# A change to a kernel

A Trainium2 kernel in Tile for eight cores. Each change is traced through the code before it is run; then its result is given, and at the end why.

## The inputs

From the reference program:

~~~python
D_MODEL = 1024
BATCH = 1
SEQ = 1024
DEPTH = 2
GRID_W = 64
CTX_LEN = 256
N_MIXERS = 2
EPS = 1e-6
D_RNN = 1024
RG_BLOCKS = 8
RG_BLOCK = D_RNN // RG_BLOCKS
CONV_W = 4
CONV_LEFT = 2
RG_C = 8.0
DA_HEADS = 8
DA_HEAD_DIM = D_MODEL // DA_HEADS // 2
ROPE_THETA = 10000.0
Q_BLOCK = 128
N_EXPERTS = 32
N_GROUPS = 4
EXPERTS_PER_GROUP = N_EXPERTS // N_GROUPS
TOP_K = 2
D_EXPERT = 512
MOE_BLOCK = 128
kernel_name = 'hybrid_rglru_diffattn_groupmoe_block'
_drawn_inputs = setup_float32
def setup_float32(seed: int = 0) -> dict:
    key = jax.random.key(0)
    ks = iter(jax.random.split(key, 40))
    f32 = jnp.float32
    nrm = lambda shape, sc: jax.random.normal(next(ks), shape, f32) * sc
    n_rg = (DEPTH + N_MIXERS - 1) // N_MIXERS
    n_da = DEPTH // N_MIXERS
    D = D_MODEL
    a8 = jax.random.uniform(next(ks), (n_rg, 2, D_RNN), f32, 0.9, 0.999)
    p = a8 ** (1.0 / RG_C)
    rg_lambda = jnp.log(p) - jnp.log1p(-p)
    return {
        'x': nrm((BATCH, SEQ, D), 1.0),
        'c': nrm((BATCH, D), 1.0),
        'ctx': nrm((BATCH, CTX_LEN, D), 1.0),
        'c_ctx': nrm((D,), 1.0),
        'w_mod': nrm((DEPTH, D, 6 * D), 0.5 * D ** -0.5),
        'b_mod': nrm((DEPTH, 6 * D), 0.02),
        'norm1_g': 1.0 + nrm((DEPTH, D), 0.05),
        'norm2_g': 1.0 + nrm((DEPTH, D), 0.05),
        'rg_w_in': nrm((n_rg, D, 2 * D_RNN), D ** -0.5),
        'rg_conv_w': nrm((n_rg, CONV_W, D_RNN), CONV_W ** -0.5),
        'rg_conv_b': nrm((n_rg, D_RNN), 0.02),
        'rg_gate_a_w': nrm((n_rg, 2, RG_BLOCKS, RG_BLOCK, RG_BLOCK), RG_BLOCK ** -0.5),
        'rg_gate_a_b': nrm((n_rg, 2, D_RNN), 0.02),
        'rg_gate_x_w': nrm((n_rg, 2, RG_BLOCKS, RG_BLOCK, RG_BLOCK), RG_BLOCK ** -0.5),
        'rg_gate_x_b': nrm((n_rg, 2, D_RNN), 0.02),
        'rg_lambda': rg_lambda,
        'rg_w_out': nrm((n_rg, D_RNN, D), D_RNN ** -0.5),
        'da_w_qkv': nrm((n_da, D, 3 * D), D ** -0.5),
        'da_lambda': nrm((n_da, 4, DA_HEAD_DIM), 0.1),
        'da_subln_g': 1.0 + nrm((n_da, 2 * DA_HEAD_DIM), 0.05),
        'da_w_o': nrm((n_da, D, D), D ** -0.5),
        'router_w': nrm((D, N_EXPERTS), D ** -0.5),
        'router_bias': nrm((N_EXPERTS,), 0.01),
        'moe_w_gate': nrm((DEPTH, N_EXPERTS, D, D_EXPERT), D ** -0.5),
        'moe_w_up': nrm((DEPTH, N_EXPERTS, D, D_EXPERT), D ** -0.5),
        'moe_w_down': nrm((DEPTH, N_EXPERTS, D_EXPERT, D), D_EXPERT ** -0.5),
        'final_g': 1.0 + nrm((D,), 0.05),
    }
def setup_float32(seed=0):
    import zlib
    import numpy as np
    out = dict(_drawn_inputs(seed))
    spreads = {}
    factors = {'rg_gate_a_b': 6.961, 'rg_gate_x_b': 4.724, 'da_subln_g': 4.146}
    for name, (base, spread) in spreads.items():
        noise = np.random.default_rng([zlib.crc32(name.encode()), seed]).standard_normal(out[name].shape)
        drawn = base * np.exp(spread * noise) if base else spread * noise
        out[name] = __import__('jax').numpy.asarray(drawn.astype(out[name].dtype))
    for name, factor in factors.items():
        out[name] = (out[name] * factor).astype(out[name].dtype)
    return out
def setup_inputs():
    return {k: jnp.asarray(v).astype(jnp.bfloat16) for k, v in setup_float32(0).items()}
~~~

## The kernel

This version passes the check below. Parts that the changes do not touch are left out, as marked.

~~~python
import math
import numpy as np
import ml_dtypes
import concourse.bass as bass
from concourse import mybir
BF = mybir.dt.bfloat16
F = mybir.dt.float32
HF = mybir.dt.float16
U32 = mybir.dt.uint32
I32 = mybir.dt.int32
A = mybir.ActivationFunctionType
O = mybir.AluOpType
X = mybir.AxisListType.X
RG = [list(range(8))]
R8 = ("core_a", "core_b", "hbm")
EPS = 1e-6
NB = 4
WS = 128 * NB - 1
NBX = 2
WX = 128 * NBX - 1
NW = 1 + -(-(1280 - WS) // WX)
def input_shard_spec():
    return {
        "w_mod": (None, None, R8),
        "b_mod": (None, R8),
        "rg_conv_w": (None, None, R8),
        "rg_conv_b": (None, R8),
        "rg_gate_a_w": (None, None, R8, None, None),
        "rg_gate_x_w": (None, None, R8, None, None),
        "rg_gate_a_b": (None, None, R8),
        "rg_gate_x_b": (None, None, R8),
        "rg_lambda": (None, None, R8),
    }
def rope_np():
    t = np.arange(1024)
    inv = 1.0 / (10000.0 ** (np.arange(16, dtype=np.float32) / 16))
    ang = np.stack([t // 64, t % 64], -1).astype(np.float32)[:, :, None] * inv
    ang = np.broadcast_to(ang[:, :, None, :], (1024, 2, 2, 16)).reshape(1024, 64)
    c, s = np.cos(ang).T, np.sin(ang).T
    cs = np.concatenate([np.concatenate([c, c], 0), np.concatenate([s, s], 0)], 1)
    rot = np.zeros((128, 128), np.float32)
    for d in range(128):
        b, o = d // 32, d % 32
        if o < 16:
            rot[b * 32 + o + 16, d] = -1.0
        else:
            rot[b * 32 + o - 16, d] = 1.0
    return cs, rot
def kernel(tc, ins, outs):
    nc = tc.nc
    pid = nc.partition_id()
    bf = ml_dtypes.bfloat16
    V, S, G, T = nc.vector, nc.scalar, nc.gpsimd, nc.tensor
    ident_np = np.eye(128, dtype=np.float32)
    tri_np = np.triu(np.ones((128, 128), np.float32))
    cs_np, rot_np = rope_np()
    cb = nc.inline_tensor(np.concatenate([ident_np, tri_np, np.ones((128, 128), np.float32), rot_np], 1).astype(bf), name="cbf")
    cf = nc.inline_tensor(ident_np, name="cidf")
    ccs = nc.inline_tensor(cs_np.astype(bf), name="crope")
    p_i = np.arange(128, dtype=np.float32)
    cols = [np.stack([r * 160 + p_i, np.ones(128)], 1) for r in range(8)]
    cols += [np.stack([(g * 4 + p_i // 32) * 160 + 128 + p_i % 32, np.ones(128)], 1) for g in range(2)]
    cols += [np.stack([r * 128 + p_i, np.ones(128)], 1) for r in range(8)]
    sh_np = np.zeros((128, 224), np.float32)
    sh_np[np.arange(32), 96 + np.arange(32)] = 1.0
    ch_np = np.concatenate([np.broadcast_to(np.where(np.arange(512) < WS, np.arange(1, 513), -1).astype(np.float32)[None], (128, 512))] + cols + [sh_np], 1)
    chf = nc.inline_tensor(ch_np.astype(np.float16), name="chf")
    cm_np = np.zeros((128, 128), np.float32)
    cm_np[:, 0:32] = np.arange(32)[None]
    cm_np[:, 86] = EPS
    cm_np[:, 87] = 1.0
    cm_np[:, 99] = -0.5
    cm_np[:, 101:100 + NW] = (WS + np.arange(NW - 1) * WX)[None]
    cm_np[0:32, 88] = 1.0
    cmf = nc.inline_tensor(cm_np, name="cmf")
    oz_np = np.zeros((64, 1280), np.float32)
    oz_np[0] = 1.0
    ozc = nc.inline_tensor(oz_np.astype(bf), name="ozc")
    htab = [nc.dram_tensor("htab0", [1280, 1024], BF), nc.dram_tensor("htab1", [1024, 1024], BF)]
    yt_ = [nc.dram_tensor("ytab%d" % h, [1280, 512], BF) for h in range(2)]
    ytab = [[t_[:] for t_ in yt_], [t_[0:1024, :] for t_ in yt_]]
    def exch(outap, inap, kind, pat):
        with tc.collective(replica_groups=RG, shared_outs=[outap], sems=1) as cc:
            inc = cc.remote_dma_broadcast_einops(outap, inap, remote_sem=cc.sems[0], **{kind: pat})
            cc.wait_inc(cc.sems[0], inc, acquire=[outap])
    def pools(stack, **kw):
        g = tc.tile_pool(**kw)
        p = g.__enter__()
        stack.append(g)
        return p
    st = []
    P = pools(st, name="P", bufs=1)
    cbt = P.tile([128, 512], BF, name="cbt")
    nc.sync.dma_start(out=cbt[:], in_=cb[:])
    identb, trib, onesb, rotb = (cbt[:, i * 128:(i + 1) * 128] for i in range(4))
    identf = P.tile([128, 128], F, name="identf")
    ch = P.tile([128, 772], HF, name="ch")
    dmy = P.tile([128, 2], F, name="dmy")
    cm = P.tile([128, 128], F, name="cm")
    iota512 = ch[:, 0:512]
    shf = ch[:, 548:772]
    iota32 = cm[:, 0:32]
    epst = cm[:, 86:87]
    vecT = P.tile([128, 96], F, name="vecT")
    mod = [P.tile([128, 48, 2], F, name="mod%d" % l) for l in range(2)]
    xo = P.tile([128, 8, 160], F, name="xo")
    rw = P.tile([128, 8, 32], BF, name="rw")
    rbias = P.tile([128, 32], BF, name="rbias")
    W0s, E_s = [], []
    EE_s = []
    EE = pools(EE_s, name="EE", bufs=1)
    Ep = pools(E_s, name="E", bufs=1, side="right")
    EPs = []
    PS = pools(EPs, name="PSE", bufs=2, space=bass.MemoryType.PSUM)
    EN = mybir.EngineType
    rows = Ep.tile([28, 128], BF, name="rows")
    rows2 = Ep.tile([53, 128], BF, name="rows2")
    onesf = Ep.tile([128, 128], F, name="onesf")
    upad = Ep.tile([128, 1286], BF, name="upad")
# ... lines 120 to 122 left out
    lv = Ep.tile([128, 4, 64], BF, name="lv")
    wmod = [EE.tile([128, 8, 768], BF, name="wmod", bufs=2) for _ in range(2)]
    xT = Ep.tile([128, 8, 1280], BF, name="xT", tag="xT")
    ssq = Ep.tile([128, 10], F, name="ssq")
    win = Ep.tile([128, 8, 256], BF, name="win")
    gw = Ep.tile([128, 4, 128], BF, name="gw")
    wout = Ep.tile([128, 8, 1024], BF, name="wout")
    zr = Ep.tile([128, 512], BF, name="zr")
    G.memset(zr[:], 0.0)
    xt_ = {}
    def load_mod(l):
        nc.sync.dma_start(out=wmod[l][:], in_=ins["w_mod"][l].rearrange("(k p) f -> p k f", p=128))
    def load_win(h):
        nc.sync.dma_start(out=win[:, :, h * 128:h * 128 + 128], in_=ins["rg_w_in"][0].rearrange("(k p) f -> p k f", p=128)[:, :, bass.ds(pid * 128 + 1024 * h, 128)])
    def load_x(t):
        xt_[t] = EE.tile([128, 1024], BF, name="xt", bufs=8)
        nc.sync.dma_start(out=xt_[t][:], in_=ins["x"][0, t * 128:(t + 1) * 128, :] if t < 8 else ins["ctx"][0, (t - 8) * 128:(t - 7) * 128, :])
    def proc_x(t, act):
        tp = PS.tile([128, 8, 128], BF, name="tpx", tag="tp")
        for k in range(8):
            T.transpose(tp[:, k, :], xt_[t][:, k * 128:(k + 1) * 128], identb)
        V.tensor_copy(xT[:, :, t * 128:(t + 1) * 128], tp[:])
        sq = EE.tile([128, 1024], BF, name="sq", bufs=2)
        if act:
            S.activation(sq[:], xt_[t][:], A.Square, accum_out=ssq[:, t:t + 1])
        else:
            V.scalar_tensor_tensor(sq[:], xt_[t][:], 1.0, xt_[t][:], op0=O.mult, op1=O.mult, accum_out=ssq[:, t:t + 1])
    CH = [(0, 512), (512, 512), (1024, 256)]
# ... lines 151 to 170 left out
    S.dma_start(out=lv[:], in_=ins["da_lambda"][:].broadcast_to([128, 4, 64]))
    S.dma_start(out=cm[:], in_=cmf[:])
    S.dma_start(out=identf[:], in_=cf[:])
    for t in (8, 9, 0, 1):
# ... lines 175 to 185 left out
    vps = PS.tile([128, 28], BF, name="vps", tag="tp")
# ... lines 187 to 192 left out
    sc_f = Ep.tile([128, 16], F, name="sc_f")
    S.activation(sc_f[:], cv, A.Silu)
    hl = Ep.tile([128, 8, 4], BF, name="hl")
# ... lines 196 to 199 left out
    sp4 = Ep.tile([128, 6], F, name="sp4")
    ls, sgl = vecT[:, 82:86], vecT[:, 86:87]
    vps2 = PS.tile([128, 53], BF, name="vps2", tag="tp")
# ... lines 203 to 205 left out
    lp = Ep.tile([128, 2, 64], F, name="lp")
    V.tensor_tensor(lp[:, 0], lv[:, 0], lv[:, 1], op=O.mult)
    V.tensor_tensor(lp[:, 1], lv[:, 2], lv[:, 3], op=O.mult)
    V.tensor_reduce(ls[:, 0:2], lp[:], axis=X, op=O.add)
    S.activation(sp4[:, 0:2], lamT, A.Exp, scale=-1.0)
    S.activation(ls[:, 0:2], ls[:, 0:2], A.Exp)
    S.activation(sp4[:, 0:2], sp4[:, 0:2], A.Ln, bias=1.0)
    gabh = Ep.tile([128, 4], F, name="gabh")
    V.tensor_scalar(gabh[:, 0:2], gab, 0.5, None, op0=O.mult)
    V.tensor_scalar(gabh[:, 2:4], gxb, 0.5, None, op0=O.mult)
    dg = Ep.tile([128, 4, 128], BF, name="dg")
# ... lines 217 to 219 left out
    def adaln(l):
        mp = PS.tile([128, 12, 2, 2], F, name="mp", tag="mm", bufs=4)
        for q in range(6):
            for k in range(8):
                T.matmul(mp[:, q].rearrange("p a b -> p (a b)"), wmod[l][:, k, q * 128:(q + 1) * 128], hl[:, k, :], start=(k == 0), stop=(k == 7))
        mown = Ep.tile([128, 6, 2], F, name="mown", bufs=2)
        V.tensor_tensor(mown[:], mp[:, 0:6, 0, :], bmodT[:, l * 6:(l + 1) * 6].unsqueeze(2).broadcast_to([128, 6, 2]), op=O.add)
        V.tensor_tensor(mown[:], mown[:], mp[:, 0:6, 1, :], op=O.add)
        exch(mod[l][:].rearrange("p (r q) c -> p r (q c)", r=8), mown[:].rearrange("p q c -> p (q c)"), "repeat", "R p f -> S p R f")
    def mv(l, m, cond):
        return mod[l][:, m * 8:(m + 1) * 8, cond]
    def gsc(pool, l, m, gv, cond, nm):
        t = pool.tile([128, 8], F, name=nm)
        V.scalar_tensor_tensor(t[:], mv(l, m, cond), 1.0, gv[:, l * 8:(l + 1) * 8], op0=O.add, op1=O.mult)
        return t
# ... lines 235 to 256 left out
    wsc = [Ep.tile([128, 8, 256], BF, name="wsc%d" % c, tag="wsc%d" % c) for c in range(2)]
    shl = Ep.tile([128, 8, 4], BF, name="shl")
# ... lines 259 to 270 left out
    rsc = Ep.tile([128, 10], F, name="rsc")
# ... lines 272 to 275 left out
    rstd = Ep.tile([128, 1280], F, name="rstd", tag="rq")
    dgr = EE.tile([128, 10, 128], F, name="dgr")
    bp = PS.tile([128, 2, 4], F, name="bp", tag="bp", bufs=1)
    bia0 = Ep.tile([128, 2, 2], F, name="bia0")
    bia = Ep.tile([128, 2, 2], F, name="bia")
    def shift_bias(yu):
        for k in range(8):
            T.matmul(bp[:, yu, :], win[:, k, yu * 128:(yu + 1) * 128], shl[:, k, :], start=(k == 0), stop=(k == 7))
        V.tensor_copy(bia0[:, yu], bp[:, yu, 0:2])
        V.tensor_tensor(bia[:, yu], bia0[:, yu], bp[:, yu, 2:4], op=O.add)
    def diag_rstd(ci):
        o, n = CH[ci]
        t0, tn = o // 128, n // 128
        V.tensor_tensor(dgr[:, t0:t0 + tn], identf[:].unsqueeze(1).broadcast_to([128, tn, 128]), rsc[:, t0:t0 + tn].unsqueeze(2).broadcast_to([128, tn, 128]), op=O.mult)
    def row_rstd(ci):
        o, n = CH[ci]
        t0, tn = o // 128, n // 128
        rp = PS.tile([128, 512], F, name="rps", tag="tp")
        T.matmul(rp[:, 0:n], onesf[:], dgr[:, t0:t0 + tn].rearrange("p t c -> p (t c)"), start=True, stop=True)
        S.copy(rstd[:, o:o + n], rp[:, 0:n])
    uoff = [2, 514, 1029]
    ysb = Ep.tile([128, 1280], F, name="ysb")
    def proj(yu, ci):
        o, n = CH[ci]
        c = 1 if ci == 2 else 0
        mp = PS.tile([128, 512], F, name="yups", tag="mm", bufs=4)
        for k in range(8):
            T.matmul(mp[:, 0:n], wsc[c][:, k, yu * 128:(yu + 1) * 128], xT[:, k, o:o + n], start=(k == 0), stop=(k == 7))
        return mp
    def unnorm(yu, ci, mp):
        o, n = CH[ci]
        c = 1 if ci == 2 else 0
        V.tensor_tensor(ysb[:, o:o + n], mp[:, 0:n], rstd[:, o:o + n], op=O.mult)
        if yu:
            S.activation(upad[:, uoff[ci]:uoff[ci] + n], ysb[:, o:o + n], A.Identity, bias=bia[:, 1, c:c + 1])
    uc = Ep.tile([128, 1280], BF, name="uc")
    def conv(ci):
        o, n = CH[ci]
        mp = PS.tile([128, 512], F, name="cps", tag="mm", bufs=4)
        for k in range(4):
            a = uoff[ci] - 2 + k
            T.matmul(mp[:, 0:n], dg[:, k, :], upad[:, a:a + n], start=(k == 0), stop=(k == 3))
        S.activation(uc[:, o:o + n], mp[:, 0:n], A.Identity, bias=convb)
# ... lines 319 to 341 left out
    wg0 = W0.tile([128, 4, 8, 512], BF, name="wg0")
    wu0 = W0.tile([128, 4, 8, 512], BF, name="wu0")
    wd0 = W0.tile([128, 4, 4, 1024], BF, name="wd0")
    def load_w(w, j, l, src):
        return nc.sync.dma_start(out=w[:, j], in_=src[l, bass.ds(pid + 8 * j, 1)].rearrange("o (k p) f -> p (o k) f", p=128))
    wl = []
    def chain(i):
        if len(wl) >= 2:
            tc.add_manual_dep(i.ins, wl[-2].ins.name, mybir.DependencyInfo(mybir.DependencyClass.Sync, mybir.DependencyReason.DATA), reason="at most two large loads in flight")
        wl.append(i)
# ... lines 352 to 358 left out
    trs = [None, Ep.tile([128, 1280], F, name="tr1")]
    tis = [Ep.tile([128, 1280], F, name="ti%d" % d) for d in range(2)]
    ats = [None, Ep.tile([128, 1280], F, name="at1")]
    def gate(gi, d, tt):
        for ci in ((2, 0, 1), (2, 1, 0))[d]:
            o, n = CH[ci]
            mp = PS.tile([128, 512], F, name="gps", tag="mm", bufs=4)
            T.matmul(mp[:, 0:n], gw[:, gi * 2 + d, :], uc[:, o:o + n], start=True, stop=True)
            S.activation(tt[:, o:o + n], mp[:, 0:n], A.Tanh, bias=gabh[:, gi * 2 + d:gi * 2 + d + 1], scale=0.5)
    def decay(d):
        S.activation(ats[d][:], trs[d][:], A.Exp, bias=sp4[:, 4 + d:5 + d], scale=sp4[:, 4 + d:5 + d])
        S.activation(trs[d][:], trs[d][:], A.Tanh, bias=sp4[:, 2 + d:3 + d], scale=sp4[:, 2 + d:3 + d])
    def gated(d):
        V.scalar_tensor_tensor(tis[d][:], tis[d][:], 1.0, uc[:], op0=O.add, op1=O.mult)
# ... lines 373 to 376 left out
    big = Ep.tile([128, 4, 1280], F, name="hbig", tag="xT")
# ... lines 378 to 388 left out
    zT = Ep.tile([128, 8, 160], BF, name="zT", tag="wsc0")
    yg = Ep.tile([128, 1280], BF, name="yg", tag="rq")
# ... lines 391 to 408 left out
    for i, (o, n) in enumerate(parts):
        V.tensor_tensor_scan(h0[:, o:o + n], at[:, o:o + n], b[:, o:o + n], prev, O.mult, O.add)
        prev = h0[:, o + n - 1:o + n]
        E_ = V if i == 2 else G
# ... lines 413 to 416 left out
    zo = Ep.tile([128, 8, 160], BF, name="zo", tag="wsc1")
    def warm(psp, tag, bufs, w, r, cnt, wp=None):
        if wp is None:
            wp = psp.tile([128, 512], F, name="warm", tag=tag, bufs=bufs)
        n_ = int(np.prod(r.shape[1:]))
        o_ = wp[:, 0:n_] if len(r.shape) == 2 else wp[:, 0:n_].rearrange("p (a b) -> p a b", b=r.shape[-1])
        for _ in range(cnt):
            T.matmul(o_, w, r, start=True, stop=True)
    warm(PS, "mm", 4, onesb, zT[:, 4:7].rearrange("p s t -> p (s t)"), 9)
    front.__exit__(None, None, None)
    exch(zo[:], zT[:], "rearrange", "R p S f -> S p R f")
    SEG = [(0, 128, 0), (128, 32, 1)]
    wqkv = P.tile([128, 8, 3, 128], BF, name="wqkv")
    rope = P.tile([128, 2, 1024], BF, name="rope")
    def mid0(t):
        for w in (wqkv[0:1, 0, 0, 0:1], rope[0:1, 0, 0:1]):
            G.tensor_copy(w, t)
        for i in range(3):
            nc.sync.dma_start(out=wqkv[:, :, i, :], in_=ins["da_w_qkv"][0].rearrange("(k p) f -> p k f", p=128)[:, :, bass.ds(pid * 128 + 1024 * i, 128)])
        nc.sync.dma_start(out=rope[:], in_=ccs[:].rearrange("p (a t) -> p a t", a=2))
    def residual(op_fn, l, m, segs, pool, psp, tag, bufs, pre, nxt=None):
        n = segs[-1][0] + segs[-1][1]
        rp = psp.tile([128, 160], F, name="rp", tag=tag, bufs=bufs)
# ... lines 440 to 443 left out
        for kk in range(10):
            if kk < 8:
                op = op_fn(kk)
            if kk >= 2:
                T.matmul(rp[:, 0:n], onesb, sqs[kk - 2][:, 0:n], start=(kk == 2), stop=(kk == 9))
            if kk < 8:
                for (o, nn, c) in segs:
                    V.scalar_tensor_tensor(xo[:, kk, o:o + nn], op[:, o:o + nn], mv(l, m, c)[:, kk:kk + 1], xo[:, kk, o:o + nn], op0=O.mult, op1=O.add)
                sqs.append(pool.tile([128, 160], BF, name="rsq", bufs=4))
                S.activation(sqs[kk][:, 0:n], xo[:, kk, 0:n], A.Square)
        order.__exit__(None, None, None)
        rs = P.tile([128, 160], F, name="rs", bufs=1)
        S.activation(rs[:, 0:n], rp[:, 0:n], A.Sqrt, bias=epst, scale=1.0 / 1024)
        ri = P.tile([128, 160], F, name="ri", bufs=1)
# ... lines 458 to 461 left out
    def mm_out(w, z, n, psp, tag, bufs):
        def fn(kk):
            op = psp.tile([128, 160], F, name="ops", tag=tag[kk % len(tag)], bufs=bufs)
            for k in range(8):
                T.matmul(op[:, 0:n], w[:, k, kk * 128:(kk + 1) * 128], z[:, k, 0:n], start=(k == 0), stop=(k == 7))
            return op
        return fn
    def normmod(pool, rs, l, mshift, gv, segs, h):
        n = segs[-1][0] + segs[-1][1]
        t1 = pool.tile([128, 8, 160], F, name="nm_t1", tag="nm_t1")
# ... lines 472 to 486 left out
    def last(comb, pool, psp, pre):
        ft = pool.tile([128, 8, 128], BF, name="ft", tag="sgm0")
        fr = pool.tile([128, 2, 512], BF, name="fr", tag="sgm1")
        fall = pool.tile([128, 2, 8, 512], BF, name="fall", tag="hT")
        fst = pool.tile([128, 2], F, name="fst")
        frs = pool.tile([128, 2], BF, name="frs")
        falls = pool.tile([128, 8, 2], BF, name="falls")
        rst = pool.tile([128, 8], F, name="rst")
        S.activation(dmy[:, 0:1], pre, A.Sqrt, bias=epst, scale=0.0)
        with tc.collective(replica_groups=RG, shared_outs=[fall[:], falls[:]], sems=3) as cc:
            rp = psp.tile([128, 160], F, name="rp", tag="up0")
            incs = [None] * 3
            for kk in range(8):
# ... lines 500 to 503 left out
                sq = pool.tile([128, 128], BF, name="fsq", bufs=2)
                S.activation(sq[:], xo[:, kk, 0:128], A.Square)
                T.matmul(rp[:, 0:1], sq[:], onesb[:, 0:1], start=(kk == 0), stop=(kk == 7))
                if kk % 4 == 0:
                    tp = psp.tile([128, 512], BF, name="ftp", tag="up1")
# ... lines 509 to 531 left out
    def moe(l, rs, wg, wu, wd, side, mid=None):
# ... lines 533 to 539 left out
        M = pools(ms, name="M%d" % l, bufs=1, side=side)
        PM = pools(ms, name="PM%d" % l, bufs=1, space=bass.MemoryType.PSUM)
        gps = [PM.tile([128, 512], F, name="gp%d" % i) for i in range(2)]
        ups = [PM.tile([128, 512], F, name="up%d" % i) for i in range(2)]
        yps = [PM.tile([128, 512], F, name="yq%d" % i) for i in range(2)]
        M2 = pools(m2s, name="MA%d" % l, bufs=1, side=side)
        h2 = M2.tile([128, 8, 160], F, name="h2f")
        h2b = M2.tile([128, 8, 128 * ns], BF, name="h2b")
        h2l = M2.tile([128, 8, 128 * ns], BF, name="h2l")
# ... lines 549 to 556 left out
        rowsb = M2.tile([128, 2, 1024], BF, name="rowsb")
        for si, (o, nn, c) in reversed(list(enumerate(segs))):
            tp = PM.tile([128, 8, 128], BF, name="tpr", tag="ty", bufs=2)
# ... lines 560 to 562 left out
        infa = M.tile([128, 8, 96], BF, name="infa")
        nw = ns + 1
        tab = htab[l][:].rearrange("(r t) f -> r t f", r=8)
        lg = PM.tile([128, 2, 32], F, name="lg", tag="ty", bufs=2)
        sg = M.tile([128, 2, 32], F, name="sg")
        ss = M.tile([128, 2, 32], F, name="ss")
        g8 = M.tile([128, 2, 4, 8], F, name="g8")
        gs4 = M.tile([128, 2, 4], F, name="gs4")
        gm = M.tile([128, 2], F, name="gm")
        m8 = M.tile([128, 2, 8], F, name="m8")
        e8 = M.tile([128, 2, 8], U32, name="e8")
        e8f = M.tile([128, 2, 2], F, name="e8f")
        oh = M.tile([128, 2, 2, 32], F, name="oh")
        msk = M.tile([128, 2, 32], BF, name="msk")
        info = M.tile([128, 3, 32], BF, name="info")
        with tc.collective(replica_groups=RG, shared_outs=[htab[l][:], infa[:]], sems=ns + 2) as cc:
            incs = [None, None]
            def send(si, f0, f1, sem):
                o, nn, c = segs[si]
                return cc.remote_dma_broadcast_einops(tab[:, o:o + nn, f0:f1], rowsb[0:nn, si, f0:f1], remote_sem=sem, repeat="R p f -> S R p f")
# ... lines 583 to 594 left out
            V.tensor_tensor(gs4[:, w_], g8[:, w_, :, 0], g8[:, w_, :, 1], op=O.add)
            V.tensor_reduce(gm[:, w_], gs4[:, w_], axis=X, op=O.max)
            V.tensor_tensor(gs4[:, w_], gs4[:, w_], gm[:, w_].unsqueeze(2).broadcast_to([128, ns, 4]), op=O.is_lt)
            V.scalar_tensor_tensor(ss[:, w_].rearrange("p s (g e) -> p (s g) e", g=4), gs4[:, w_].rearrange("p s g -> p (s g)").unsqueeze(2).broadcast_to([128, 4 * ns, 8]),
                                   -1e30, ss[:, w_].rearrange("p s (g e) -> p (s g) e", g=4), op0=O.mult, op1=O.add)
# ... lines 600 to 607 left out
            if ctx:
                V.scalar_tensor_tensor(msk[:, 1], oh[:, 1, 0], 1.0, oh[:, 1, 1], op0=O.mult, op1=O.add)
                V.tensor_scalar(msk[:, 1], msk[:, 1], cm[:, 88:89], None, op0=O.mult)
            cps = PM.tile([128, 3, 32], F, name="cps", tag="ty", bufs=2)
            T.matmul(cps[:, 0, :], trib, msk[:, 0, :], start=True, stop=True)
            T.matmul(cps[:, ns, :], onesb, msk[:, 0, :], start=True, stop=not ctx)
            if ctx:
                T.matmul(cps[:, ns, :], onesb, msk[:, 1, :], start=False, stop=True)
                T.matmul(cps[:, 1, :], onesb, msk[:, 0, :], start=True, stop=False)
                T.matmul(cps[:, 1, :], trib, msk[:, 1, :], start=False, stop=True)
            V.tensor_tensor(info[:, w_], cps[:, w_], msk[:, w_], op=O.mult)
# ... lines 619 to 629 left out
        w32 = M.tile([128, 2, 32], F, name="w32")
        w8 = M.tile([128, 2, 8], F, name="w8")
        w8b = M.tile([128, 2, 8], BF, name="w8b")
        wsum = M.tile([128, 2], F, name="wsum")
        V.tensor_tensor(w32[:, w_], oh[:, w_, 0], oh[:, w_, 1], op=O.add)
        V.tensor_tensor(w32[:, w_], w32[:, w_], sg[:, w_], op=O.mult)
        for si in range(ns):
            V.tensor_reduce(w8[:, si], w32[:, si].rearrange("p (g c) -> p c g", c=8), axis=X, op=O.add)
        V.tensor_reduce(wsum[:, w_], w8[:, w_], axis=X, op=O.add)
        V.reciprocal(wsum[:, w_], wsum[:, w_])
        V.tensor_tensor(w8b[:, w_], w8[:, w_], wsum[:, w_].unsqueeze(2).broadcast_to([128, ns, 8]), op=O.mult)
        ordered = tc.manual_schedule(engines={mybir.EngineType.DVE, mybir.EngineType.PE})
        ordered.__enter__()
        sel = M.tile([128, 8, nw, 4], F, name="sel")
        V.tensor_copy(sel[:], infa[:, :, 0:32 * nw].rearrange("p r (w j c) -> p r w j c", w=nw, c=8)[:, :, :, :, bass.ds(pid, 1)].rearrange("p r w j o -> p r w (j o)"))
        cnt = M.tile([128, 4, 8], F, name="cnt")
        V.tensor_copy(cnt[:], sel[:, :, ns, :].rearrange("p r j -> p j r"))
        inc = M.tile([128, 4, 8], F, name="inc")
        V.tensor_tensor_scan(inc[:].rearrange("p j r -> p (j r)"), cm[:, 87:88].broadcast_to([128, 32]), cnt[:].rearrange("p j r -> p (j r)"), 0.0, O.mult, O.add)
        exc = M.tile([128, 8, 4], F, name="exc")
        V.tensor_tensor(exc[:], inc[:].rearrange("p j r -> p r j"), cnt[:].rearrange("p j r -> p r j"), op=O.subtract)
        code = sel[:, :, 0:ns, :]
        pos = M.tile([128, nt, 4], F, name="pos")
        V.tensor_tensor(pos[:].rearrange("p (r w) j -> p r w j", w=ns), code, exc[:].unsqueeze(2).broadcast_to([128, 8, ns, 4]), op=O.add)
        pj = M.tile([128, nt, 4], F, name="pj")
        V.scalar_tensor_tensor(pj[:].rearrange("p (r w) j -> p r (w j)", w=ns), code.rearrange("p r w j -> p r (w j)"), 0.5, pos[:].rearrange("p (r w) j -> p r (w j)", w=ns), op0=O.is_gt, op1=O.mult)
        nt2 = 10 if ctx else 8
        def pack(src, nm):
            col = M.tile([128, nt2], F, name=nm)
            sv = src[:].rearrange("p (r w) j -> p r w j", w=ns)
            V.tensor_reduce(col[:, 0:8], sv[:, :, 0, :], axis=X, op=O.add)
            if ctx:
                cx = M.tile([128, 8], HF, name=nm + "c")
                with nc.allow_low_precision("slot numbers up to 1280 are exact in fp16"):
                    V.tensor_reduce(cx[:], sv[:, :, 1, :], axis=X, op=O.add)
                cp = PM.tile([128, 2], F, name=nm + "p", tag="ty", bufs=2)
                for q in range(4):
                    T.matmul(cp[:], shf[:, 96 - 32 * q:224 - 32 * q], cx[:].rearrange("p (g q) -> p q g", q=4)[:, q], start=(q == 0), stop=(q == 3))
                V.tensor_copy(col[:, 8:10], cp[:])
            return col
        slot = pack(pj, "slot")
        tcol = ch[:, 512:532] if ctx else ch[:, 532:548]
        big = M3.tile([128, 16, 1024], BF, name="big", tag="big")
        xgT = big[:, 0:8, :]
        hT = M3.tile([128, 4, 2048], BF, name="hT", tag="hT")
        yT = M3.tile([128, 8, 1024], BF, name="yT")
        sgms = [M3.tile([128, 512], F, name="sgm%d" % i) for i in range(2)]
        for t_ in gps + ups + yps + sgms:
            tc.keep_in_program_order(S.activation(t_[:], iota512, A.Copy, scale=0.0))
        def gather(gcol, b):
            xg = big[:, 8 + b]
            G.indirect_dma_start(out=xg, out_offset=None, in_=htab[l][:], in_offset=bass.IndirectOffsetOnAxis(ap=gcol, axis=0))
            return xg
        PEe, DVe = mybir.EngineType.PE, mybir.EngineType.DVE
        def onehot(col, w, nm):
            ips = PM.tile([128, 4, 2], F, name=nm, tag="ty", bufs=2)
            for t in range(nt2):
                oht = M.tile([128, 512], HF, name="oht", bufs=4)
                V.tensor_scalar(oht[:, 0:128 * w], iota512[:, 0:128 * w], col[:, t:t + 1], None, op0=O.is_equal)
                for j in range(w):
                    T.matmul(ips[:, j, :], oht[:, j * 128:(j + 1) * 128], tcol[:, 2 * t:2 * t + 2], start=(t == 0 and j == 0), stop=(t == nt2 - 1 and j == w - 1))
            isb = M.tile([128, 4, 2], F, name="isb", bufs=2)
            gi = M.tile([128, 4], U32, name="gi" + nm)
            V.tensor_copy(gi[:, 0:w], ips[:, 0:w, 0])
            V.tensor_copy(isb[:, 0:w], ips[:, 0:w])
            return isb, gi
        def scat_rows(isb, w, nm):
            tf = M.tile([128, 4], F, name="tf", bufs=2)
            V.tensor_scalar(tf[:, 0:w], isb[:, 0:w, 1], -8192.0, 8192.0, op0=O.mult, op1=O.add)
            V.tensor_tensor(tf[:, 0:w], tf[:, 0:w], isb[:, 0:w, 0], op=O.add)
            sci = M.tile([128, 4], U32, name="sci" + nm)
            V.tensor_copy(sci[:, 0:w], tf[:, 0:w])
            return sci
        def index(col, w, nm):
            isb, gi = onehot(col, w, nm)
            return gi, scat_rows(isb, w, nm)
        cti = M.tile([128, 16], I32, name="cti")
        def extents(base, nm, ws=WS):
            en = M.tile([128, 5], F, name="en" + nm)
            nn_ = M.tile([128, 4], F, name="nn" + nm)
            zz = M.tile([128, 4], F, name="zz" + nm)
            ci = M.tile([128, 8], I32, name="ci" + nm)
            V.memset(en[:, 0:1], 0.0)
            if base is None:
                V.tensor_scalar(en[:, 1:5], inc[:, :, 7], float(ws), None, op0=O.min)
            else:
                V.tensor_scalar(en[:, 1:5], inc[:, :, 7], base, 0.0, op0=O.subtract, op1=O.max)
                V.tensor_scalar(en[:, 1:5], en[:, 1:5], float(ws), None, op0=O.min)
            V.tensor_tensor(nn_[:], en[:, 1:5], en[:, 0:4], op=O.subtract)
            V.tensor_scalar(zz[:], nn_[:], 0.5, float(ws), op0=O.is_lt, op1=O.mult)
            V.tensor_scalar(ci[:, 0:4], nn_[:], 1.0, None, op0=O.max)
            V.tensor_tensor(ci[:, 4:8], en[:, 0:4], zz[:], op=O.max)
            return ci
        why = "clamped to the window above"
        def offs(ci, ety):
            return nc.values_load_multi_w_load_instructions(ci[0:1, 4:8], engines=(ety,), min_val=0, max_val=512, skip_runtime_bounds_check_because=why)[1]
        def regs(ci, eng, ety):
            nv = nc.values_load_multi_w_load_instructions(ci[0:1, 0:4], engines=(ety,), min_val=1, max_val=512, skip_runtime_bounds_check_because=why)[1]
            sr = [eng.shape_register(j) for j in range(4)]
            eng.move_shape(sr, [[(1, v)] for v in nv])
            return sr
        isb1, gi = onehot(slot, NB, "ips")
        xg = [gather(gi[:, j:j + 1], j) for j in range(NB)]
        ci1 = extents(None, "1")
        tot = M.tile([128, 2], I32, name="tot")
        V.tensor_copy(tot[:, 0:1], inc[:, 3, 7:8])
        wn = M.tile([128, NW], F, name="wn")
        wc = M.tile([128, 1], F, name="wc")
        V.tensor_scalar(wn[:], cm[:, 100:100 + NW], inc[:, 3, 7:8], None, op0=O.is_lt)
        V.tensor_reduce(wc[:], wn[:], axis=X, op=O.add)
        V.tensor_copy(tot[:, 1:2], wc[:])
        sci = scat_rows(isb1, NB, "1")
        V.memset(xgT[:, :, 512:1024], 0.0)
        V.memset(yT[:, :, 0:512], 0.0)
        dw = M.tile([128, 8, 160], BF, name="dw")
        for si, (o, nn, c) in enumerate(segs):
            G.tensor_tensor(dw[0:nn, :, o:o + nn], identb[0:nn, 0:nn].unsqueeze(1).broadcast_to([nn, 8, nn]), w8b[0:nn, si].unsqueeze(2).broadcast_to([nn, 8, nn]), op=O.mult)
        ordered.__exit__(None, None, None)
        def xe(j):
            return big[:, 8 + 4 * ((j - 1) % 2):12 + 4 * ((j - 1) % 2), :].rearrange("p a (b c) -> p (a b) c", c=512) if j else xgT[:, :, 0:512]
        def take(j, dv, gv):
            V.tensor_copy(xe(j)[:, :, 0:256], xgT[:, :, bass.ds(dv[j], 256)])
            G.tensor_copy(xe(j)[:, :, 256:512], xgT[:, :, bass.ds(gv[j] + 256, 256)])
        def gateup(j, sr, ar, then=None):
            for f in range(4):
                gp, up = gps[f % 2], ups[f % 2]
                for w, ps in ((wg, gp), (wu, up)):
                    for k in range(8):
                        T.matmul(ps[:].shape_from_register(sr[j]), w[:, j, k, f * 128:(f + 1) * 128], xe(j)[:, k, :].shape_from_register(sr[j]), start=(k == 0), stop=(k == 7))
                sgm = sgms[f % 2]
                S.activation(sgm[:].shape_from_register(ar[j]), gp[:].shape_from_register(ar[j]), A.Silu)
                V.tensor_tensor(hT[:, f, j * 512:(j + 1) * 512], sgm[:], up[:], op=O.mult)
                if then is not None:
                    then(f)
        def down(j, c, sr, cr, yp, act):
            for f in range(4):
                T.matmul(yp[:].shape_from_register(sr[j]), wd[:, j, f, c * 128:(c + 1) * 128], hT[:, f, j * 512:(j + 1) * 512].shape_from_register(sr[j]), start=(f == 0), stop=(f == 3))
            (S.copy if act else V.tensor_copy)(yT[:, c, bass.ds(cr[act][j], 512)], yp[:])
        def flat(ap):
            return ap.rearrange("p o f -> p (o f)")
        scat = [[], []]
        def rows_out(h, sc, loop=False):
            for b in range(NBX if loop else NB):
                tp = PM.tile([128, 4, 128], BF, name="tpy", tag="ty", bufs=2)
                for c in range(4):
                    T.transpose(tp[:, c, :], yT[:, 4 * h + c, b * 128:(b + 1) * 128], identb)
                yr = M3.tile([128, 512], BF, name="yr", tag="yrx" if loop else "yr", bufs=2 if loop else 4)
                (S.copy if b % 2 else V.tensor_copy)(yr[:], tp[:].rearrange("p a b -> p (a b)"))
                sc_ = G.indirect_dma_start(out=ytab[l][h], out_offset=bass.IndirectOffsetOnAxis(ap=sc[:, b:b + 1], axis=0), in_=yr[:], in_offset=None, oob_is_err=False)
                if not loop:
                    for o_ in scat[h]:
                        tc.declare_no_dep(sc_.ins, o_.ins.name, reason="the blocks' rows are disjoint")
                    scat[h].append(sc_)
        ACe, POe = mybir.EngineType.Activation, mybir.EngineType.Pool
        nov = nc.values_load(tot[0:1, 0:1], min_val=0, max_val=1280, skip_runtime_bounds_check_because="at most every token")
        with tc.If(nov > WS):
            nwin = nc.values_load(tot[0:1, 1:2], min_val=1, max_val=NW, skip_runtime_bounds_check_because="one for the first window and one for each later window that is reached")
            with tc.For_i(1, nwin) as it:
                wsl = M.tile([128, nt2], F, name="wsl")
                V.tensor_scalar(wsl[:], slot[:], cm[:, bass.ds(it + 100, 1)], None, op0=O.subtract)
                V.scalar_tensor_tensor(wsl[:], wsl[:], WX + 0.5, wsl[:], op0=O.is_lt, op1=O.mult)
                g3, s3 = index(wsl, NBX, "ips3")
                ci3 = extents(cm[:, bass.ds(it + 100, 1)], "3", WX)
                for b in range(NBX):
                    xw = gather(g3[:, b:b + 1], 4 + b)
                    tp = PM.tile([128, 8, 128], BF, name="tpg", tag="ty", bufs=2)
                    for k in range(8):
                        T.transpose(tp[:, k, :], xw[:, k * 128:(k + 1) * 128], identb)
                    V.tensor_copy(xgT[:, :, b * 128:(b + 1) * 128], tp[:])
                with tc.For_i(0, 4) as jx:
                    nx = nc.values_load(ci3[0:1, bass.ds(jx, 1)], engines=(PEe,), min_val=1, max_val=512, skip_runtime_bounds_check_because=why)
                    ox = nc.values_load(ci3[0:1, bass.ds(jx + 4, 1)], engines=(DVe,), min_val=0, max_val=512, skip_runtime_bounds_check_because=why)
                    sx = T.shape_register(4)
                    T.move_shape([sx], [[(1, nx)]])
                    V.tensor_copy(xe(1), xgT[:, :, bass.ds(ox, 512)])
                    with tc.For_i(0, 4) as fx:
                        for w, ps in ((wg, gps[0]), (wu, ups[0])):
                            for k in range(8):
                                T.matmul(ps[:].shape_from_register(sx), flat(w[:, bass.ds(jx, 1), k, bass.ds(fx * 128, 128)]), xe(1)[:, k, :].shape_from_register(sx), start=(k == 0), stop=(k == 7))
                        S.activation(sgms[0][:], gps[0][:], A.Silu)
                        V.tensor_tensor(flat(hT[:, bass.ds(fx, 1), 0:512]), sgms[0][:], ups[0][:], op=O.mult)
                    with tc.For_i(0, 8) as cx:
                        for f in range(4):
                            T.matmul(yps[0][:].shape_from_register(sx), flat(wd[:, bass.ds(jx, 1), f, bass.ds(cx * 128, 128)]), hT[:, f, 0:512].shape_from_register(sx), start=(f == 0), stop=(f == 3))
                        V.tensor_copy(flat(yT[:, bass.ds(cx, 1), bass.ds(ox, 512)]), yps[0][:])
                for h in range(2):
                    rows_out(h, s3, True)
        S.activation(dmy[:, 0:1], identf[:, 0:1], A.Silu, scale=0.0)
        flow = tc.manual_schedule(engines={PEe, DVe, ACe, POe})
        flow.__enter__()
        pr = regs(ci1, T, PEe)
        cr = offs(ci1, DVe), offs(ci1, ACe)
        ar = regs(ci1, S, ACe)
        gr = offs(ci1, POe)
        warm(PM, "", 1, onesb, cbt[:], 3, gps[0])
        for b in range(NB):
            tp = PM.tile([128, 8, 128], BF, name="tpg", tag="ty", bufs=2)
            for k in range(8):
                T.transpose(tp[:, k, :], xg[b][:, k * 128:(k + 1) * 128], identb)
            bs = slice(b * 128, (b + 1) * 128)
            V.tensor_copy(xgT[:, 0:4, bs], tp[:, 0:4])
            S.copy(xgT[:, 4:8, bs], tp[:, 4:8])
        for j in (1, 2):
            take(j, cr[0], gr)
        for j in range(4):
            def early(f):
                if j == 2 and f == 0:
                    take(3, cr[0], gr)
                for c in ((0,), (1, 2), (3,), (4, 5))[f] if j else ():
                    down(j - 1, c, pr, cr, yps[c % 2], 1)
            gateup(j, pr, ar, early)
            if j == 0 and mid:
                mid(hT[0:1, 0, 0:1])
        ybk = yps + gps + ups
        nd = [0]
        def downs(j, cs):
            for c in cs:
                down(j, c, pr, cr, ybk[nd[0] % 6], nd[0] % 2)
                nd[0] += 1
        downs(3, range(4))
        downs(0, (6, 7))
        rows_out(0, sci)
        yb = M3.tile([128, 2, 8, 1024], BF, name="yb", tag="big")
        with tc.collective(replica_groups=RG, shared_outs=[yb[:]], sems=2) as cc:
            ri = []
            for h in range(2):
                if h:
                    for j in (1, 2):
                        downs(j, (6, 7))
                    downs(3, range(4, 8))
                    rows_out(1, sci)
                yv = ytab[l][h].rearrange("(s t) f -> s t f", s=8)
                ri.append(sum(cc.remote_dma_broadcast_einops(yb[0:nn, si, :, h * 512:(h + 1) * 512], yv[:, o:o + nn, :], remote_sem=cc.sems[h], rearrange="R S p f -> S p R f")
                              for si, (o, nn, c) in enumerate(segs)))
            flow.__exit__(None, None, None)
            warm(PM, "mm", 1, onesb, hT[:, 3, 1536:2048], 8, gps[0])
            for h in range(2):
                cc.wait_inc(cc.sems[h], ri[h], acquire=[yb[0:nn, si, :, h * 512:(h + 1) * 512] for si, (o, nn, c) in enumerate(segs)])
        def comb(kd):
            tg = ("ty", "yq0", "ty", "yq1")[kd % 4]
            op = PM.tile([128, 160], F, name="cmb", tag=tg, bufs=2 if tg == "ty" else 1)
            for si, (o, nn, c) in enumerate(segs):
                for r in range(8):
                    T.matmul(op[:, o:o + nn], yb[0:nn, si, r, kd * 128:(kd + 1) * 128], dw[0:nn, r, o:o + nn], start=(r == 0), stop=(r == 7))
            return op
        if ctx:
            rs2 = residual(comb, l, 5, segs, M, PM, "up0", 1, hT[:, 3, 2047:2048])
        else:
            rs2 = last(comb, M3, PM, hT[:, 3, 2047:2048])
        for g in reversed(m3s):
            g.__exit__(None, None, None)
        for g in reversed(ms):
            g.__exit__(None, None, None)
        return rs2
    rs = residual(mm_out(wout, zo, 160, PS, ("mm",), 4), 0, 2, SEG, Ep, PS, "rp", 1, zT[:, 7, 0:1], A.Sigmoid)
    for g in reversed(EPs):
        g.__exit__(None, None, None)
    for g in reversed(E_s):
        g.__exit__(None, None, None)
    rs = moe(0, rs, wg0, wu0, wd0, "right", mid0)
    for g in reversed(W0s):
        g.__exit__(None, None, None)
    W1bs = []
    W1b = pools(W1bs, name="W1b", bufs=1, side="right")
    wg1 = W1b.tile([128, 4, 8, 512], BF, name="wg1")
    wu1 = W1b.tile([128, 4, 8, 512], BF, name="wu1")
    wd1 = W1b.tile([128, 4, 4, 1024], BF, name="wd1")
    at_s = []
    Ap = pools(at_s, name="A", bufs=1)
    PA = pools(at_s, name="PA", bufs=1, space=bass.MemoryType.PSUM)
    wo = Ap.tile([128, 8, 1024], BF, name="wo")
    h1 = Ap.tile([128, 8, 160], BF, name="h1")
    hT = Ap.tile([128, 2, 8, 4, 160], BF, name="hTall")
    normmod(Ap, rs, 1, 0, n1g, SEG, h1)
    with tc.collective(replica_groups=RG, shared_outs=[hT[:, 0], hT[:, 1]], sems=2) as cc:
        ri = [cc.remote_dma_broadcast_einops(hT[:, h].rearrange("p r k t -> p r (k t)"), h1[:, 4 * h:4 * h + 4].rearrange("p k t -> p (k t)"), remote_sem=cc.sems[h], repeat="R p f -> S p R f") for h in range(2)]
        for h in range(2):
            cc.wait_inc(cc.sems[h], ri[h], acquire=[hT[:, h]])
    G.tensor_copy(wo[0:1, 0, 0:1], hT[0:1, 1, 0, 0, 0:1])
    nc.sync.dma_start(out=wo[:], in_=ins["da_w_o"][0].rearrange("(k p) f -> p k f", p=128))
    qb = Ap.tile([128, 1024], BF, name="qb")
    kb = Ap.tile([128, 1024], BF, name="kb")
    qA = [Ap.tile([128, 1024], BF, name="qA%d" % i) for i in range(2)]
    kA = [Ap.tile([128, 1280], BF, name="kA%d" % i) for i in range(2)]
    zm = [Ap.tile([128, 128], BF, name="zm%d" % i, bufs=1) for i in range(4)]
    vt = Ap.tile([128, 10, 136], BF, name="vt")
# ... lines 916 to 922 left out
    KQ2 = [PA.tile([128, 2, 512], F, name="qkps", tag="s", bufs=2) for _ in range(2)]
    KQ = [KQ2[q // 2][:, q % 2] for q in range(4)]
    CV = PA.tile([128, 4, 128], F, name="cvps", tag="st", bufs=2)
    VV = [PA.tile([128, 4, 128], F, name="vvps", tag="o", bufs=2) for _ in range(2)]
    def qkv_v(h, v2):
        for t in range(4):
            for k in range(4):
                T.matmul(VV[v2][:, t, :], hT[:, h, v2 * 4 + t, k, 0:128], wqkv[:, 4 * h + k, 2, :], start=(h == 0 and t == 0 and k == 0), stop=(h == 1 and t == 3 and k == 3))
    def qkv_c(h, hc):
        for k in range(4):
            for t in range(2):
                T.matmul(CV[:, t, :], wqkv[:, 4 * h + k, 1, :], hc[:, t, k, :], start=(h == 0 and k == 0 and t == 0), stop=False)
            for t in range(2):
                T.matmul(CV[:, 2 + t, :], hc[:, t, k, :], wqkv[:, 4 * h + k, 2, :], start=False, stop=(h == 1 and k == 3 and t == 1))
    warm(PA, "o", 2, onesb, h1[:, 0:3].rearrange("p k t -> p (k t)"), 11)
    for h in range(2):
        hc = Ap.tile([128, 2, 4, 128], BF, name="hc", bufs=2)
# ... lines 940 to 952 left out
    for q4 in range(4):
        dst, fA, isq, o = (kb, kA, False, q4 * 512) if q4 < 2 else (qb, qA, True, (q4 - 2) * 512)
        mp = KQ[q4]
        rp = PA.tile([128, 512], F, name="rotps", tag="st", bufs=2)
# ... lines 957 to 959 left out
        t1 = Ap.tile([128, 512], F, name="rt1", bufs=2)
        t2 = Ap.tile([128, 512], F, name="rt2", bufs=2)
# ... lines 962 to 972 left out
    ofa = Ap.tile([128, 8, 128], F, name="ofa", tag="nm_t1")
    s2 = Ap.tile([128, 8], F, name="s2")
    oT = Ap.tile([128, 8, 128], BF, name="oT")
    KC = [(0, 512), (512, 512), (1024, 256)]
    sps, mxs, pTs, ops_, rcs, of1s = {}, {}, {}, {}, {}, {}
    NQ = 8
    BL = [(i, b0, bn) for i in range(2) for b0, bn in ((0, 4), (4, 4), (8, 2))]
    def qsl(p):
        return slice(p * 128, (p + 1) * 128)
    def a_s(p, c):
        o, n = KC[c]
        sps[p] = PA.tile([128, 2, 512], F, name="sps", tag="s", bufs=2)
        for i in (1, 0):
            own = slice(64 * i, 64 * i + 64)
            T.matmul(sps[p][:, 1 - i, 0:n], qA[i][own, qsl(p)], kA[i][own, o:o + n], start=True, stop=True)
        if c == 0:
            mxs[p] = Ap.tile([128, 2, 4], F, name="mx", bufs=2)
        V.tensor_reduce(mxs[p][:, :, c], sps[p][:, :, 0:n], axis=X, op=O.max)
        if c == 2:
            V.tensor_reduce(zm[p % 4][:, 0:128:64], mxs[p][:, :, 0:3], axis=X, op=O.max, negate=True)
    def a_r(p):
        T.matmul(sps[p][:, 1, 256:384], zm[p % 4][:], identb, start=True, stop=True)
        for i in range(2):
            r0 = 64 - 64 * i
            S.copy(qA[i][r0:r0 + 1, qsl(p)], sps[p][r0:r0 + 1, 1, 256:384])
    def a_t(p, j):
        i, b0, bn = BL[j]
        if j % 3 == 0:
            pTs[p, i] = Ap.tile([128, 10, 128], BF, name="pT", bufs=3)
        sp = PA.tile([128, 4, 128], F, name="stps", tag="st", bufs=2)
        for kt in range(bn):
            T.matmul(sp[:, kt, :], kA[i][:, (b0 + kt) * 128:(b0 + kt + 1) * 128], qA[i][:, qsl(p)], start=True, stop=True)
        S.activation(pTs[p, i][:, b0:b0 + bn, :], sp[:, 0:bn, :], A.Exp)
    def a_v(p, j):
        i, b0, bn = BL[j]
        if j == 0:
            ops_[p] = PA.tile([128, 2, 256], F, name="op", tag="o", bufs=2)
        for kt in range(b0, b0 + bn):
            T.matmul(ops_[p][:, i, 0:129], pTs[p, i][:, kt, :], vt[:, kt, 0:129], start=(kt == 0), stop=(kt == 9))
    def a_rc(p):
        rcs[p] = Ap.tile([128, 2], F, name="rc", bufs=2)
        V.reciprocal(rcs[p][:], ops_[p][:, :, 128])
        V.tensor_scalar(rcs[p][:, 1:2], rcs[p][:, 1:2], ls[:, 3:4], None, op0=O.mult)
    def a_o1(p):
        of1s[p] = Ap.tile([128, 128], F, name="of1", bufs=2)
        S.activation(of1s[p][:], ops_[p][:, 1, 0:128], A.Copy, scale=rcs[p][:, 1:2])
    def a_of(p):
        V.scalar_tensor_tensor(ofa[:, p, :], ops_[p][:, 0, 0:128], rcs[p][:, 0:1], of1s[p][:], op0=O.mult, op1=O.add)
    def a_sq(p):
        of2 = Ap.tile([128, 128], F, name="of2", bufs=2)
        S.activation(of2[:], ofa[:, p, :], A.Square, accum_out=s2[:, p:p + 1])
        G.tensor_scalar(s2[:, p:p + 1], s2[:, p:p + 1], 128.0 * EPS, None, op0=O.add)
        G.tensor_tensor(s2[:, p:p + 1], s2[:, p:p + 1], cm[:, 99:100], op=O.pow)
        G.tensor_scalar(ob[:, p, :], ofa[:, p, :], s2[:, p:p + 1], None, op0=O.mult)
    ob = Ap.tile([128, 8, 128], BF, name="ob")
# ... lines 1028 to 1030 left out
    def load_next(t):
        w1, src = ((wg1, ins["moe_w_gate"]), (wu1, ins["moe_w_up"]), (wd1, ins["moe_w_down"]))[nl[0] // 4]
        G.tensor_copy(w1[0:1, nl[0] % 4, 0, 0:1], t)
        load_w(w1, nl[0] % 4, 1, src)
        nl[0] += 1
# ... lines 1036 to 1047 left out
    tp = PA.tile([128, 2, 1024], BF, name="otp", tag="s", bufs=2)
# ... lines 1049 to 1053 left out
    oo = Ap.tile([128, 8, 128], BF, name="oo")
    exch(oo[:], oT[:], "rearrange", "R p S f -> S p R f")
    warm(PA, "o", 2, onesb, oT[:, 4:8].rearrange("p k t -> p (k t)"), 8)
    rs = residual(mm_out(wo, oo, 128, PA, ("st", "s"), 2), 1, 2, SEG[:1], Ap, PA, "o", 2, oT[:, 7, 0:1], A.Sigmoid)
    for g in reversed(at_s):
# ... lines 1059 to 1064 left out
~~~

## The check

Each version is built for the chip and then run in the instruction-level simulator with its race detector on. The run must end, and the outputs must be finite and agree with the reference within bounds. A version can fail by a data race, a semaphore race, a deadlock, NaN or inf, wrong values, a read of memory that it has not written, or a refusal by the build. The simulator fills memory that was never written with NaN and refuses most reads of bytes that still belong to an earlier tile. Tile gives a tile its slot at its first write; tiles of one tag take their slots in the order in which the code first writes them, while other ready work may be reordered; a deadlock over slots is found when the kernel is built. The race detector takes semaphore waits and drains, with what follows from them, as order. Queue order serves between TensorE's matmuls and transposes, except in the row-tile case below; on another engine it does not order a compute instruction's write after an earlier compute instruction's read, whatever the distance. It also counts as data races, when nothing orders them, two engines on one PSUM bank and 32-partition quadrant, reads included; two matmuls from different row tiles of one tiling mode into one bank and quadrant; and two Pool instructions in which different Q7 cores both read or both write the same 16 partitions, the cores being counted from each operand's start partition. A wait on an engine's compute instruction covers its earlier compute instructions. Most reads of SBUF or PSUM bytes last written under another tensor's name are refused, padding included.

## Change 1, to the kernel above

~~~diff
--- before.py
+++ after.py
@@ -730,16 +730,11 @@
             return sr
         isb1, gi = onehot(slot, NB, "ips")
         xg = [gather(gi[:, j:j + 1], j) for j in range(NB)]
-        ci1 = extents(None, "1")
         tot = M.tile([128, 2], I32, name="tot")
         V.tensor_copy(tot[:, 0:1], inc[:, 3, 7:8])
-        wn = M.tile([128, NW], F, name="wn")
-        wc = M.tile([128, 1], F, name="wc")
-        V.tensor_scalar(wn[:], cm[:, 100:100 + NW], inc[:, 3, 7:8], None, op0=O.is_lt)
-        V.tensor_reduce(wc[:], wn[:], axis=X, op=O.add)
-        V.tensor_copy(tot[:, 1:2], wc[:])
+        ci1 = extents(None, "1")
         sci = scat_rows(isb1, NB, "1")
-        V.memset(xgT[:, :, 512:1024], 0.0)
+        V.memset(xgT[:, :, 128 * NB:1024], 0.0)
         V.memset(yT[:, :, 0:512], 0.0)
         dw = M.tile([128, 8, 160], BF, name="dw")
         for si, (o, nn, c) in enumerate(segs):
@@ -783,6 +778,12 @@
         ACe, POe = mybir.EngineType.Activation, mybir.EngineType.Pool
         nov = nc.values_load(tot[0:1, 0:1], min_val=0, max_val=1280, skip_runtime_bounds_check_because="at most every token")
         with tc.If(nov > WS):
+            wn = M.tile([128, NW], F, name="wn")
+            wc = M.tile([128, 1], F, name="wc")
+            V.tensor_scalar(wn[:], cm[:, 100:100 + NW], inc[:, 3, 7:8], None, op0=O.is_lt)
+            V.tensor_reduce(wc[:], wn[:], axis=X, op=O.add)
+            V.tensor_copy(tot[:, 1:2], wc[:])
+            V.memset(xgT[:, :, 128 * NBX:512], 0.0)
             nwin = nc.values_load(tot[0:1, 1:2], min_val=1, max_val=NW, skip_runtime_bounds_check_because="one for the first window and one for each later window that is reached")
             with tc.For_i(1, nwin) as it:
                 wsl = M.tile([128, nt2], F, name="wsl")
@@ -815,13 +816,13 @@
                 for h in range(2):
                     rows_out(h, s3, True)
         S.activation(dmy[:, 0:1], identf[:, 0:1], A.Silu, scale=0.0)
+        tc.no_sync_barrier()
         flow = tc.manual_schedule(engines={PEe, DVe, ACe, POe})
         flow.__enter__()
         pr = regs(ci1, T, PEe)
         cr = offs(ci1, DVe), offs(ci1, ACe)
         ar = regs(ci1, S, ACe)
         gr = offs(ci1, POe)
-        warm(PM, "", 1, onesb, cbt[:], 3, gps[0])
         for b in range(NB):
             tp = PM.tile([128, 8, 128], BF, name="tpg", tag="ty", bufs=2)
             for k in range(8):
~~~

### Trace

1. Hunks in order.
 - Hunk 1 moves `ci1 = extents(None, "1")` below the first `tot` copy. It takes the `wn`/`wc`/`tot[:, 1:2]` lines out of the straight path and writes the `xgT` memset bound as `128 * NB`. Buffers: `inc`, `tot`, `wn`, `wc`, `xgT` (rows 0 to 7 of `big`).
 - Hunk 2 puts `wn`, `wc` and the `tot[:, 1:2]` copy inside `tc.If(nov > WS)`, and adds `V.memset(xgT[:, :, 128 * NBX:512], 0.0)` there.
 - Hunk 3 adds `tc.no_sync_barrier()` before the `flow` schedule and removes `warm(PM, "", 1, onesb, cbt[:], 3, gps[0])`, three matmuls into the PSUM bank of `gps[0]`.

2. Constants. `NB = 4` gives `WS = 511`; `NBX = 2` gives `WX = 255`. `NW = 1 + ceil(769 / 255) = 1 + 4 = 5`. `128 * NB` is 512, so the outer memset covers columns 512 to 1023 as before. The new inner memset covers 256 to 511.

3. Does the moved `extents` lose an operand? It reads `inc[:, :, 7]` and writes `en1`, `nn1`, `zz1` and `ci1`. The `tot[:, 0:1]` copy now in front of it reads `inc[:, 3, 7:8]`. Neither writes what the other reads, and both sit on VectorE inside the `ordered` schedule, after the scan that writes `inc`. `scat_rows(isb1, ...)` still follows `onehot`, so the rotation of `isb` and `tf` (bufs=2) keeps its order. `cmf` columns 100 to 104, read through `cm[:, 100:100 + NW]`, hold 0, 511, 766, 1021 and 1276; they come from the DMA into `cm`.

4. Who writes each half of `tot` before it is read? `nov` is loaded from `tot[0:1, 0:1]`, written by the straight-path copy. `nwin` is loaded from `tot[0:1, 1:2]`, and its only occurrence is inside the `If`, after the new copy from `wc`. The chain `wn` (is_lt against the per-partition fp32 scalar `inc[:, 3, 7:8]`), reduce to `wc`, cast to I32 is all SBUF on VectorE. Each link is a tracked dependency, so Tile puts in the waits that the Trainium skill's VectorE page says same-engine read-after-write needs. No use of `wn`, `wc` or `tot[:, 1:2]` is printed after the `If`, so an untaken branch leaves no unwritten value to be read.

5. Do the tiles created inside the branch raise a slot question? `wn` and `wc` are single-use names in `M`, allocated at their first write. They keep the same shapes, 20 and 4 bytes per partition before padding. `wsl`, `g3` and `ci3` already take slots inside the same block. Space does not grow.

6. Is the branch taken on these inputs? Suppose it were, in the version before the change. The window loop writes `xgT[:, :, 0:256]` with two blocks. At `jx = 0`, `ox` is normally 0, and `V.tensor_copy(xe(1), xgT[:, :, bass.ds(ox, 512)])` reads columns 0 to 511. Columns 256 to 511 had no writer by then: the outer memset begins at 512, and the main transposes come later. That read would be refused.
 - A second sign: `xe(1)` is `big[:, 8:12]`, exactly the four rows where `xg[0..3]` wait to be transposed after the branch. A taken branch would therefore spoil the first window.
 - The earlier version passes, so no core has more than 511 tokens. With two of eight cores per token, the mean is 320 in layer 0 and 256 in layer 1. The branch body is built but not executed.

7. The new inner memset, as built: VectorE, bf16, SBUF, 3-D pattern, legal. Its bytes are rows 0 to 7 of `big`; the gathers in flight write rows 8 to 11, so nothing overlaps. With the branch untaken, is `xgT[:, :, 256:512]` still written on the main path? Trips b = 0, 1, 2, 3 cover columns 0-127, 128-255, 256-383 and 384-511. In each, VectorE writes k 0 to 3 and ScalarE writes k 4 to 7. `take` reads at most to offset 511 + 511 = 1022, and columns from 512 are zeroed by the outer memset. Fully covered.

8. What hung on the removed `warm`? It left finite values in all 512 columns of `gps[0]`. Readers of `gps[0]`: `S.activation(sgm[:].shape_from_register(ar[j]), gp[:].shape_from_register(ar[j]), A.Silu)` reads only n columns, the same count that the matmuls write. The later `ybk` rotation reads `yp[:]` in full, but `S.activation(t_[:], iota512, A.Copy, scale=0.0)` has zeroed every column of `gps`, `ups`, `yps` and `sgms`. `gps[1]` never had a warm write and has the same readers. Columns beyond n are zero or earlier finite sums.

9. Accumulation bits: ScalarE writes do not change `has_written`, the Trainium skill's PSUM page states. The first matmul of each group carries a start flag (`start=(k == 0)` in `gateup`, `start=(f == 0)` in `down`), which clears the bank's bits and overwrites, so no leftover of `warm` is needed for a correct sum.

10. Waits that went with `warm`: its first matmul waited on ScalarE's zeroing of `gps[0]`. At j = 0, f = 0 the first `gateup` matmul into `gps[0]` is now the next PE write there, and that dependency is traced from its own access. The second operand, `cbt`, is read anyway by the transposes through `identb`. PE's new neighbours are the shape-register loads and the transposes into the `ty` banks; two live tiles never share a bank, so no new bank pair arises.

11. Could `tc.no_sync_barrier()` close a cycle? By its name it adds order without semaphores. If it orders earlier instructions before later ones, a deadlock would need a printed instruction before it that waits on one after it. Candidates:
 - `ty` (bufs=2): the tiles before the barrier (`tpr`, `lg`, `cps`, `slotp`, `ips`, `ips3`, branch `tpg`, `tpy`) have all their readers before it, and the first later `tpg` waits only on those.
 - `big`: the second use, `yb`, is after the barrier and waits on accesses that precede it in program order.
 - `yr`, `sgm` and `oht`: the same direction.
 - `ordered` is exited before and `flow` entered after, so no schedule straddles it.
 No backward wait is printed. If the call only limits reordering, it removes no wait either, so no race can follow from it.

12. Pool order: the `dw` products are issued before the barrier and the `take` copies after it. They write `dw` and `big[:, 8:16]` respectively. The `take` copies into rows 8 to 15 still need the `xg` transposes done, by the tracked dependency on `big`. The diff changes no Pool instruction.

13. Forecast: a pass is expected. The riskiest new access is the load of `tot[0:1, 1:2]`, whose writer moved into the branch; `V.tensor_copy(tot[:, 1:2], wc[:])` ahead of it in the same block closes it. For the removed `warm`, the zeroing `S.activation(t_[:], iota512, A.Copy, scale=0.0)` closes the full-width reads. The remaining doubt is how the builder treats the barrier; a build-time deadlock would be the likeliest fault.

Verdict before the run: it passes the check (chance of passing: 88 in 100).

### Result

The version passed the check.

## Why change 1 passed

A near version read memory that it had not written, or went out of bounds:

~~~text
concourse.bass_interp.WorkerFailure: Worker process crashed during simulation: 1 (exit code 1), 2 (exit code 1), 3 (exit code 1), 4 (exit code 1), 5 (exit code 1), 6 (exit code 1), 7 (exit code 1), 8 (exit code 1)
Worker 1 raised RuntimeError: Attempt to read data for sbuf tensor big_1060 (id: 124) accessed memory that's potentially conflicting with
- upad_128 (line 119, id: 20)
- hbig_663 (line 377, id: 77)
(The other workers' errors are in this exception's `raised`, and on stderr.)
~~~

From that version to this one:

~~~diff
--- before.py
+++ after.py
@@ -15,5 +15,5 @@
 R8 = ("core_a", "core_b", "hbm")
 EPS = 1e-6
-NB = 2
+NB = 4
 WS = 128 * NB - 1
 NBX = 2
@@ -731,14 +731,9 @@
         isb1, gi = onehot(slot, NB, "ips")
         xg = [gather(gi[:, j:j + 1], j) for j in range(NB)]
-        ci1 = extents(None, "1")
         tot = M.tile([128, 2], I32, name="tot")
         V.tensor_copy(tot[:, 0:1], inc[:, 3, 7:8])
-        wn = M.tile([128, NW], F, name="wn")
-        wc = M.tile([128, 1], F, name="wc")
-        V.tensor_scalar(wn[:], cm[:, 100:100 + NW], inc[:, 3, 7:8], None, op0=O.is_lt)
-        V.tensor_reduce(wc[:], wn[:], axis=X, op=O.add)
-        V.tensor_copy(tot[:, 1:2], wc[:])
+        ci1 = extents(None, "1")
         sci = scat_rows(isb1, NB, "1")
-        V.memset(xgT[:, :, 512:1024], 0.0)
+        V.memset(xgT[:, :, 128 * NB:1024], 0.0)
         V.memset(yT[:, :, 0:512], 0.0)
         dw = M.tile([128, 8, 160], BF, name="dw")
@@ -784,4 +779,10 @@
         nov = nc.values_load(tot[0:1, 0:1], min_val=0, max_val=1280, skip_runtime_bounds_check_because="at most every token")
         with tc.If(nov > WS):
+            wn = M.tile([128, NW], F, name="wn")
+            wc = M.tile([128, 1], F, name="wc")
+            V.tensor_scalar(wn[:], cm[:, 100:100 + NW], inc[:, 3, 7:8], None, op0=O.is_lt)
+            V.tensor_reduce(wc[:], wn[:], axis=X, op=O.add)
+            V.tensor_copy(tot[:, 1:2], wc[:])
+            V.memset(xgT[:, :, 128 * NBX:512], 0.0)
             nwin = nc.values_load(tot[0:1, 1:2], min_val=1, max_val=NW, skip_runtime_bounds_check_because="one for the first window and one for each later window that is reached")
             with tc.For_i(1, nwin) as it:
@@ -816,4 +817,5 @@
                     rows_out(h, s3, True)
         S.activation(dmy[:, 0:1], identf[:, 0:1], A.Silu, scale=0.0)
+        tc.no_sync_barrier()
         flow = tc.manual_schedule(engines={PEe, DVe, ACe, POe})
         flow.__enter__()
@@ -822,5 +824,4 @@
         ar = regs(ci1, S, ACe)
         gr = offs(ci1, POe)
-        warm(PM, "", 1, onesb, cbt[:], 3, gps[0])
         for b in range(NB):
             tp = PM.tile([128, 8, 128], BF, name="tpg", tag="ty", bufs=2)
~~~

The fragile place is columns 256 to 511 of `xgT`, rows 0 to 7 of `big`. The near version had `NB = 2`: its block loop transposed only columns 0 to 255, and `V.memset(xgT[:, :, 512:1024], 0.0)` began at 512. Nothing on the path wrote the gap, yet `V.tensor_copy(xe(1), xgT[:, :, bass.ds(ox, 512)])` in the overflow branch and the copies in `take` both reach into it.

With `WS = 255` and a mean of 320 tokens per core in layer 0, at least one core must enter `tc.If(nov > WS)`. The message says a read of `big` met bytes that still belong to `upad` and `hbig`. It does not name the instruction; likely it is the branch copy on a core that takes the branch, and `take` on any other. The rule, from the check's text, is that most reads of bytes that still belong to an earlier tile are refused.

In this version `NB = 4` makes the four trips of `for b in range(NB)` write columns 0 to 511, and `V.memset(xgT[:, :, 128 * NB:1024], 0.0)` writes the rest, so `take` finds every byte written. Inside the branch, `V.memset(xgT[:, :, 128 * NBX:512], 0.0)` fills the same gap, but the branch is not run on these inputs. The passing kernel already had `NB = 4`, which protected it.

On a chip. No chip run of this version is shown, and a pass in the simulator leaves that open.

The trace in hindsight. The forecast was right. Step 7 decided it: four blocks cover columns 0 to 511, the outer memset covers 512 to 1023, and `take` reads no further than 1022. Step 6 had already found the gap that the near version's message shows, and inferred from the earlier pass that the branch is untaken. Step 11 rested partly on a guess from the name of `tc.no_sync_barrier()`; the result settles that the build accepts it without a deadlock, and that removing `warm` leaves no refused read in the run. Step 6's remark that a taken branch would overwrite `xg[0..3]` through `xe(1)` also holds in the passing version, and is not run.

To carry over. When a change alters a window count or moves a fill under a condition, list the columns written on each path and compare them with the widest read at a register-held offset, including the path where the condition is false.
